# A change to a kernel

A Trainium2 kernel in raw Bass for eight cores. Each change is traced through the code before it is run; then its result is given, and at the end why.

## The reference

~~~python
import math
import jax, jax.numpy as jnp
from jax import lax
import numpy as np
D_MODEL = 1024
BATCH = 4
SEQ = 8192
DEPTH = 1
ATTN_HEADS = 8
HEAD_DIM = 64
ATTN_QK_WIDTH = ATTN_HEADS * 2 * HEAD_DIM
ATTN_V_WIDTH = ATTN_HEADS * 2 * HEAD_DIM
ATTN_WIDTH = ATTN_V_WIDTH
CONV_WIDTH = D_MODEL
CONV_K = 3
N_BRANCHES = 2
NUM_BUCKETS = 32
MAX_DISTANCE = 128
Q_BLOCK = 128
DEEPNORM_ALPHA = (2.0 * DEPTH) ** 0.25
DEEPNORM_BETA = (8.0 * DEPTH) ** -0.25
LN_EPS = 1e-5
RMS_EPS = 1e-5
NEG_INF = -1e30
IN_WIDTHS = [ATTN_QK_WIDTH, ATTN_QK_WIDTH, ATTN_V_WIDTH, ATTN_WIDTH,
             CONV_WIDTH, CONV_WIDTH, CONV_WIDTH, CONV_WIDTH]
IN_SPLITS = [int(s) for s in np.cumsum(IN_WIDTHS)[:-1]]
IN_TOTAL = int(sum(IN_WIDTHS))
kernel_name = "hybrid_diffattn_shortconv_gated_merge"
def layer_norm(x, gain=None, bias=None):
    xf = x.astype(jnp.float32)
    mu = jnp.mean(xf, axis=-1, keepdims=True)
    var = jnp.mean(jnp.square(xf - mu), axis=-1, keepdims=True)
    y = (xf - mu) * lax.rsqrt(var + LN_EPS)
    if gain is not None:
        y = y * gain.astype(jnp.float32) + bias.astype(jnp.float32)
    return y.astype(x.dtype)
def t5_bucket(rel):
    n = jnp.maximum(-rel, 0)
    max_exact = NUM_BUCKETS // 2
    is_small = n < max_exact
    nf = jnp.maximum(n, 1).astype(jnp.float32)
    large = max_exact + (jnp.log(nf / max_exact) / math.log(MAX_DISTANCE / max_exact)
                         * (NUM_BUCKETS - max_exact)).astype(jnp.int32)
    large = jnp.minimum(large, NUM_BUCKETS - 1)
    return jnp.where(is_small, n, large)
def diff_attention(q, k, v, lam, rel_bias):
    b_, s_, _ = q.shape
    nb = s_ // Q_BLOCK
    q = q * (HEAD_DIM ** -0.5)
    q = q.reshape(b_, nb, Q_BLOCK, ATTN_HEADS, 2, HEAD_DIM).transpose(1, 0, 3, 4, 2, 5)
    k = k.reshape(b_, s_, ATTN_HEADS, 2, HEAD_DIM).transpose(0, 2, 3, 1, 4)
    v = v.reshape(b_, s_, ATTN_HEADS, 2 * HEAD_DIM).transpose(0, 2, 1, 3)
    qpos = jnp.arange(s_, dtype=jnp.int32).reshape(nb, Q_BLOCK)
    kpos = jnp.arange(s_, dtype=jnp.int32)
    def block(args):
        q_blk, qp = args
        rel = kpos[None, :] - qp[:, None]
        bias = rel_bias[t5_bucket(rel)].astype(jnp.float32).transpose(2, 0, 1)
        s = jnp.einsum('bhiqd,bhikd->bhiqk', q_blk, k).astype(jnp.float32)
        s = s + bias[None, :, None]
        s = jnp.where((rel <= 0)[None, None, None], s, NEG_INF)
        p = jax.nn.softmax(s, axis=-1)
        a = p[:, :, 0] - lam * p[:, :, 1]
        return jnp.einsum('bhqk,bhkd->bhqd', a.astype(v.dtype), v)
    o = lax.map(block, (q, qpos))
    return o.transpose(1, 0, 3, 2, 4).reshape(b_, s_, ATTN_HEADS, 2 * HEAD_DIM)
def short_conv(bg, cg, xin, conv_w):
    v = cg * xin
    vp = jnp.pad(v, ((0, 0), (CONV_K - 1, 0), (0, 0)))
    s_ = v.shape[1]
    conv = conv_w[0] * vp[:, 0:s_] + conv_w[1] * vp[:, 1:s_ + 1] + conv_w[2] * vp[:, 2:s_ + 2]
    return bg * conv
def hybrid_layer(x, mod, w_in, lq1, lk1, lq2, lk2, subln_gain, rel_bias, conv_w,
                 w_branch, w_gate, b_gate, w_out, ln_gain, ln_bias, lambda_init):
    shift, scale, gate = jnp.split(mod, 3, axis=-1)
    u = layer_norm(x) * (1.0 + scale[:, None]) + shift[:, None]
    proj = jnp.einsum('bsd,de->bse', u, w_in)
    q, k, v, z_a, bg, cg, xin, z_c = jnp.split(proj, IN_SPLITS, axis=-1)
    lam = (jnp.exp(jnp.sum(lq1.astype(jnp.float32) * lk1.astype(jnp.float32)))
           - jnp.exp(jnp.sum(lq2.astype(jnp.float32) * lk2.astype(jnp.float32)))
           + lambda_init)
    o = diff_attention(q, k, v, lam, rel_bias).astype(jnp.float32)
    o = o * lax.rsqrt(jnp.mean(jnp.square(o), axis=-1, keepdims=True) + RMS_EPS)
    o = (o * subln_gain.astype(jnp.float32) * (1.0 - lambda_init)).astype(x.dtype)
    y_attn = o.reshape(x.shape[0], x.shape[1], ATTN_WIDTH) * jax.nn.silu(z_a)
    y_conv = short_conv(bg, cg, xin, conv_w) * jax.nn.silu(z_c)
    g_a, g_c = jnp.split(jax.nn.sigmoid(jnp.einsum('bsd,de->bse', u, w_gate) + b_gate), 2, axis=-1)
    merged = (g_a * jnp.einsum('bse,ed->bsd', y_attn, w_branch[0])
              + g_c * jnp.einsum('bse,ed->bsd', y_conv, w_branch[1]))
    out = jnp.einsum('bsd,de->bse', merged, w_out)
    return layer_norm(DEEPNORM_ALPHA * x + (1.0 + gate[:, None]) * out, ln_gain, ln_bias)
def setup_inputs(seed: int = 0) -> dict:
    key = jax.random.key(seed)
    ks = jax.random.split(key, 24)
    f32 = jnp.float32
    d = D_MODEL
    x = jax.random.normal(ks[0], (BATCH, SEQ, d), f32)
    c = jax.random.normal(ks[1], (BATCH, d), f32)
    w_ada = jax.random.normal(ks[2], (DEPTH, d, 3 * d), f32) * (d ** -0.5) * 0.1
    b_ada = jax.random.normal(ks[3], (DEPTH, 3 * d), f32) * 0.02
    col_scale = [1.0, 1.0, DEEPNORM_BETA, 1.0, 1.0, 1.0, DEEPNORM_BETA, 1.0]
    pieces = [jax.random.normal(kk, (DEPTH, d, wdt), f32) * (d ** -0.5) * sc
              for kk, wdt, sc in zip(jax.random.split(ks[4], len(IN_WIDTHS)), IN_WIDTHS, col_scale)]
    w_in = jnp.concatenate(pieces, axis=-1)
    lambda_q1 = jax.random.normal(ks[5], (DEPTH, HEAD_DIM), f32) * 0.1
    lambda_k1 = jax.random.normal(ks[6], (DEPTH, HEAD_DIM), f32) * 0.1
    lambda_q2 = jax.random.normal(ks[7], (DEPTH, HEAD_DIM), f32) * 0.1
    lambda_k2 = jax.random.normal(ks[8], (DEPTH, HEAD_DIM), f32) * 0.1
    subln_gain = 1.0 + 0.02 * jax.random.normal(ks[9], (DEPTH, 2 * HEAD_DIM), f32)
    rel_bias = jax.random.normal(ks[10], (NUM_BUCKETS, ATTN_HEADS), f32) * 0.3
    conv_w = jax.random.normal(ks[11], (DEPTH, CONV_K, CONV_WIDTH), f32) * (CONV_K ** -0.5)
    w_branch = jax.random.normal(ks[12], (DEPTH, N_BRANCHES, ATTN_WIDTH, d), f32) * (ATTN_WIDTH ** -0.5) * DEEPNORM_BETA
    w_gate = jax.random.normal(ks[13], (DEPTH, d, N_BRANCHES * d), f32) * (d ** -0.5)
    b_gate = jax.random.normal(ks[14], (DEPTH, N_BRANCHES * d), f32) * 0.1
    w_out = jax.random.normal(ks[15], (DEPTH, d, d), f32) * (d ** -0.5) * DEEPNORM_BETA
    ln_gain = 1.0 + 0.02 * jax.random.normal(ks[16], (DEPTH, d), f32)
    ln_bias = 0.02 * jax.random.normal(ks[17], (DEPTH, d), f32)
    return {"x": x, "c": c, "w_ada": w_ada, "b_ada": b_ada, "w_in": w_in,
            "lambda_q1": lambda_q1, "lambda_k1": lambda_k1, "lambda_q2": lambda_q2, "lambda_k2": lambda_k2,
            "subln_gain": subln_gain, "rel_bias": rel_bias, "conv_w": conv_w, "w_branch": w_branch,
            "w_gate": w_gate, "b_gate": b_gate, "w_out": w_out, "ln_gain": ln_gain, "ln_bias": ln_bias}
def reference(x, c, w_ada, b_ada, w_in, lambda_q1, lambda_k1, lambda_q2, lambda_k2,
              subln_gain, rel_bias, conv_w, w_branch, w_gate, b_gate, w_out, ln_gain, ln_bias):
    h = x
    for l in range(DEPTH):
        lambda_init = 0.8 - 0.6 * math.exp(-0.3 * l)
        mod = jnp.einsum('bd,de->be', c, w_ada[l]) + b_ada[l]
        h = hybrid_layer(h, mod, w_in[l], lambda_q1[l], lambda_k1[l], lambda_q2[l], lambda_k2[l],
                         subln_gain[l], rel_bias, conv_w[l], w_branch[l], w_gate[l], b_gate[l],
                         w_out[l], ln_gain[l], ln_bias[l], lambda_init)
    return h
~~~

## The kernel

This version passes the check below. Parts that the changes do not touch are left out, as marked.

~~~python
import math
from contextlib import ExitStack
import numpy as np
import concourse.bass as bass
import concourse.mybir as mybir
from concourse.bass_utils import run_bass_kernel_spmd
F32 = mybir.dt.float32
BF16 = mybir.dt.bfloat16
ALU = mybir.AluOpType
AF = mybir.ActivationFunctionType
AX = mybir.AxisListType
D = 1024
S = 8192
# ... lines 14 to 19 left out
NT = 8
def MM(out, lhsT, rhs, start=True, stop=True):
    return lambda e: e.matmul(out(), lhsT(), rhs(), start=start, stop=stop)
# ... lines 23 to 33 left out
def TT(out, in0, in1, op):
    return lambda e: e.tensor_tensor(out(), in0(), in1(), op)
# ... lines 36 to 39 left out
def STT(out, in0, scalar, in1, op0, op1):
    return lambda e: e.scalar_tensor_tensor(out(), in0(), scalar, in1(), op0, op1)
def CP(out, in_):
    return lambda e: e.tensor_copy(out(), in_())
class Pool:
    def __init__(self, name, units, aps, fifo=True):
        self.name, self.units, self.aps, self.fifo = name, units, aps, fifo
        self.queue, self.ptr = [], 0
class VB:
    __slots__ = ("pool", "slot", "nt", "nd", "ops", "base", "i")
    def __init__(self, pool):
        self.pool, self.slot, self.nt, self.nd = pool, None, 0, 0
        self.ops, self.base = [], []
        self.i = len(pool.queue)
        pool.queue.append(self)
    def ap(self):
        return self.pool.aps[self.slot]
class Op:
    __slots__ = ("engs", "dur", "fns", "dma", "deps", "nwait", "succ", "vbs", "fresh", "prio", "seq", "kind",
                 "pair", "gate", "eng", "start", "end", "idx", "need", "sem", "val", "prev", "lat", "done", "sched",
# ... lines 60 to 68 left out
    def op(self, engs, dur, fns, reads=(), writes=(), prio=5, kind="x", nbytes=0, lat=0.0):
# ... lines 70 to 72 left out
        o.fns = fns if isinstance(fns, list) else [fns]
        o.dma = o.engs[0] == "sp"
        o.prio, o.seq, o.kind, o.nbytes, o.lat = prio, len(self.ops), kind, nbytes, lat
        o.pair, o.gate, o.succ, o.sched, o.done = None, 0.0, [], False, False
        o.need, o.sem, o.val, o.prev, o.idx = False, None, None, 0, 0
        deps, seen, fresh, vbs = [], set(), [], []
        wset = list(dict.fromkeys(writes))
        ws = set(wset)
# ... lines 81 to 111 left out
        o.deps, o.fresh, o.vbs = deps, fresh, vbs
# ... lines 113 to 124 left out
    def dma(self, out, in_, reads=(), writes=(), prio=5, nbytes=65536):
        return self.op("sp", 0.43, (lambda e: e.dma_start(out=out(), in_=in_())), reads, writes, prio, "dma", nbytes)
# ... lines 127 to 137 left out
    last = h.pop()
# ... lines 139 to 176 left out
    st = {"fi": 0, "si": 0, "pi": 0, "fil": 0.0, "mode": "x", "dma": 0.0}
# ... lines 178 to 180 left out
        if o.kind in ("F", "S", "PV"):
# ... lines 182 to 212 left out
        for vb, s_ in taken:
# ... lines 214 to 296 left out
        _, o, a = best
# ... lines 298 to 318 left out
        first = True
# ... lines 320 to 348 left out
def emit(nc, es, order):
# ... lines 350 to 391 left out
    def mk(e):
        def body(eng):
            waited = {}
            for o in by.get(e, ()):
# ... lines 396 to 404 left out
                for k, (sem, val) in w.items():
                    if waited.get(k, 0) < val:
# ... lines 407 to 415 left out
            if e == "sp":
                for i, sem in enumerate(dsems):
# ... lines 418 to 456 left out
def build_nc():
    nc = bass.Bass("TRN2", target_bir_lowering=False, dynamic_dma_scratch_size=1024)
    def din(name, shape, dt=F32):
        return nc.dram_tensor(name, list(shape), dt, kind="ExternalInput").ap()
    x_all = din("x_all", [S, D])
    x_own = din("x_own", [4096, D])
# ... lines 463 to 481 left out
    out = nc.dram_tensor("out", [4096, D], F32, kind="ExternalOutput").ap()
    def scr(name, shape, dt):
        return nc.dram_tensor(name, list(shape), dt, kind="Internal")
    kT_scr = scr("kT_scr", [8, NT, 128, 1024], BF16).ap()
    v_scr = scr("v_scr", [8, NT, 128, 8, 128], BF16).ap()
    q_scr = scr("q_scr", [NT, 8, 128, 512], BF16).ap()
    uT_scr = scr("uT_scr", [NT, 128, 8, 512], BF16).ap()
# ... lines 489 to 495 stand in the diff
        g = Graph()
        def sb(name, shape, dt=F32):
            return es.enter_context(nc.sbuf_tensor(name, list(shape), dt))
        def mkpool(name, n, shape, dt=F32, fifo=True):
            ts = [sb(f"{name}{i}", shape, dt) for i in range(n)]
            return Pool(name, [((name, i),) for i in range(n)], [t[:] for t in ts], fifo)
        PS = [es.enter_context(nc.psum_tensor(f"ps{i}", [128, 1024], F32)) for i in range(4)]
        PSB = [p.bitcast(BF16) for p in PS]
        bank = [PS[b // 2][:, (b % 2) * 512:(b % 2 + 1) * 512] for b in range(8)]
        bankb = [PSB[b // 2][:, (b % 2) * 1024:(b % 2) * 1024 + 512] for b in range(8)]
        PSS = Pool("PSS", [(0, 1), (2, 3)], [PS[0][:], PS[1][:]], fifo=True)
        PSV = Pool("PSV", [(4, 5)], [PS[2][:]], fifo=True)
        PSF = Pool("PSF", [(6,), (7,)], [6, 7], fifo=False)
        PSA = Pool("PSA", [(b,) for b in range(6)], [0, 1, 2, 3, 4, 5], fifo=False)
        PSE = Pool("PSE", [(b,) for b in (6, 7, 4, 5, 0, 1, 2, 3)], [6, 7, 4, 5, 0, 1, 2, 3], fifo=False)
        def bf(vb):
            return lambda: bank[vb.ap()]
# ... lines 513 to 519 stand in the diff
        G1h = sb("G1h", [128, D])
        LGT = sb("LGT", [128, 4, 512])
        lg_rep = LGT[:, 0:2].rearrange("p a b -> p (a b)")
        lb_rep = LGT[:, 2:4].rearrange("p a b -> p (a b)")
        lv = sb("lv", [128, 4, 64])
        lsm = sb("lsm", [128, 8])
        neglam = sb("neglam", [128, 1])
        gain04 = sb("gain04", [128, 1])
# ... lines 528 to 537 left out
        PX = mkpool("X", 2, [128, D])
        PST = mkpool("ST", 2, [128, 1024])
        PXN = mkpool("XN", 8, [128, D], BF16)
        PSM = mkpool("SM", 6, [128, 16])
        UT = sb("UT", [128, 8, 2, 8, 64], BF16)
        BIG = sb("BIG", [128, 4, 8, 512], BF16)
        PBIG = Pool("BIG", [(("BIG", i, 0), ("BIG", i, 1)) for i in range(4)], [BIG[:, i] for i in range(4)])
        PUT = Pool("UT", [tuple(("UT", i) for i in range(8)), tuple(("BIG", i, o) for i in (2, 3) for o in range(2))],
                   [UT[:], BIG[:, 2:4].rearrange("p a b c -> p (a b c)").rearrange(
                       "p (k o t s) -> p k o t s", k=8, o=2, t=8)])
        PUT1 = Pool("UT", PUT.units[:1], PUT.aps[:1])
        PW = mkpool("W", 11, [128, 1024], BF16)
        PK = mkpool("K", 4, [128, 1024], BF16)
        PV_ = mkpool("V", 4, [128, 8, 128], BF16)
        PQ = mkpool("Q", 3, [128, 512], BF16)
        PKS = mkpool("KS", 3, [128, 8, 2, 64], BF16)
        PQS_ = mkpool("QB", 4, [128, 512], BF16)
        PVS = mkpool("VS", 3, [128, 512], BF16)
        PBT = sb("PBT", [128, 8, 2, 512], BF16)
        PPB = Pool("PB", [(("PB", i),) for i in range(8)], [PBT[:, i] for i in range(8)])
        QST = sb("QST", [128, 7, 2, 512], BF16)
        PQS = Pool("QS", [(("QS", i),) for i in range(7)], [QST[:, i] for i in range(7)])
        POE = mkpool("OE", 3, [128, 2, 512])
        PTH = mkpool("TH", 4, [128, 512], fifo=False)
# ... lines 562 to 564 left out
        PTA = Pool("TA", [(("TA", i),) for i in range(7)], [TAT[:, i] for i in range(7)])
        PX0 = Pool("X0", list(PX.units) + [(("PB", i), ("PB", i + 1)) for i in (0, 2, 4, 6)] +
# ... lines 567 to 591 left out
        def A(t):
            return lambda: t
        SEQ = {}
        def ld(t, src, key, prio=0, nb=65536, after=()):
# ... lines 596 to 602 left out
        def memset(t, v, key, n=0.2):
            g.op("dve", n, (lambda e: e.memset(t, v)), [], [(key, 0)], 0)
        memset(rba[32:33, :], -30000.0, "rba1")
# ... lines 606 to 614 stand in the diff
            return vb.ap().bitcast(F32)
        def ada():
            rows_ = [pse() for _ in range(4)]
            for k in range(8):
                w = bigvb()
# ... lines 620 to 623 left out
                for n in range(4):
                    g.op("pe", 0.9, MM((lambda vb=rows_[n]: bank[vb.ap()][0:1, :]), A(ccol[:, k:k + 1]), wv(n),
                                       start=(k == 0), stop=(k == 7)), [(w, 0), ("ccol", 0)], [(rows_[n], 0)],
                         kind="F")
            cvb = pse()
            for n in (2, 3, 0, 1):
# ... lines 630 to 632 left out
                fns = [MM((lambda b=4 * n + i_: bank[cvb.ap()][:, b:b + 1]),
# ... lines 634 to 639 left out
        def ln_block(src, pr=6, px=None):
            xb, xn, sm = VB(px or PX), VB(PXN), VB(PSM)
# ... lines 642 to 652 left out
            g.op("dve", 0.81, (lambda e: e.tensor_scalar(xn.ap(), xb.ap(), sm.ap()[:, 12:13], sm.ap()[:, 14:15],
                                                         ALU.subtract, ALU.mult)),
                 [(xb, 0), (sm, 2), (sm, 3)], [(xn, 0)], pr)
            return xn
        def ln_tile(j, ts=range(8)):
            SEQ.setdefault(("xn", j), []).extend(
                [ln_block(x_all[(8 * j + t) * 128:(8 * j + t + 1) * 128, :], 2 if j < 2 else 6, PX0 if j < 2 else PX)
                 for t in ts])
        uses = {}
        def wunit(name):
# ... lines 663 to 669 stand in the diff
                if name[0] == "wo":
                    def v2(f):
                        return lambda: f().rearrange("p (k c) -> p k c", k=2)
                    gs = G1h[:, name[1] * 512:(name[1] + 1) * 512]
                    g.op("dve", 1.25, TT(v2(w.ap), v2(s_.ap), A(gs.unsqueeze(1).broadcast_to([128, 2, 512])), ALU.mult),
                         [(s_, 0), ("G1h", name[1])], [(w, 0)], 4)
                else:
                    flex((0.98, 0.70), ACTV(w.ap, s_.ap, AF.Copy), CP(w.ap, s_.ap), [(s_, 0)], [(w, 0)], 4)
                if n == first:
                    g.dma(A(w_bf[u]), w.ap, reads=[(w, 0)], writes=[("wbf", u)], prio=4, nbytes=1 << 18)
            else:
                g.dma(w.ap, A(w_bf[u]), reads=[("wbf", u)], writes=[(w, 0)], prio=2, nbytes=1 << 18)
            return w
        def flex(durs, fa, fd, reads, writes, prio):
            o = g.op(("act", "dve"), durs, None, reads, writes, prio)
            def f(e):
                return fa(e) if o.eng == "act" else fd(e)
            o.fns = [f]
            return o
        def fevac(dst, src, reads, writes, prio=2, scale=None, durs=(0.6, 0.69)):
            if scale is None:
                flex(durs, ACTV(dst, src, AF.Copy), CP(dst, src), reads, writes, prio)
            else:
                flex(durs, ACTV(dst, src, AF.Copy, scale=scale), TS(dst, src, scale, None, ALU.mult),
                     reads, writes, prio)
        def fgroup(vb, mms, reads):
            step = 2
            for i in range(0, len(mms), step):
                sub = mms[i:i + step]
                rd = []
                for r in reads[i:i + step]:
                    rd += r
                g.op("pe", sum(m[1] for m in sub), [m[0] for m in sub], rd, [(vb, 0)], kind="F")
        def pse():
            return VB(PSE if SEQ.get("wide") else PSF)
        def mm8(lhs, rhs, reads, n=512):
            vb = pse()
            mms, rds = [], []
# ... lines 708 to 713 left out
        def wcol(w):
            return lambda k: (lambda: w.ap()[:, k * 128:(k + 1) * 128])
        def t_groups(j, halves=(0, 1)):
# ... lines 717 to 720 left out
            for hf in halves:
                for k in range(8):
                    vb = pse()
                    fns = [TR((lambda vb=vb, b=b: bankb[vb.ap()][:, b * 128:(b + 1) * 128]),
                              (lambda x=xns[4 * hf + b], k=k: x.ap()[:, k * 128:(k + 1) * 128]), A(ident[:]))
                           for b in range(4)]
                    g.op("pe", 0.24, fns, [(xns[4 * hf + b], 0) for b in range(4)] + [("ident", 0)], [(vb, 0)],
                         kind="F")
                    def o_(k=k, hf=hf):
                        return uT.ap()[:, k, :, hf * 4:(hf + 1) * 4, :].rearrange("p o t s -> p t o s")
                    def i_(vb=vb):
# ... lines 732 to 736 left out
            if 1 in halves:
                g.dma(A(uT_scr[j]), (lambda: uT.ap()[:, :, 0].rearrange("p k t s -> p k (t s)")),
                      reads=[(uT, k, hf) for k in range(8) for hf in range(2)], writes=[("uTs", j)], prio=4,
                      nbytes=1 << 20)
        def k_group(m, js):
            w = wunit(("k", m))
            for j in js:
                uT = SEQ["uT", j]
                ks = VB(PKS0 if j < 2 else PKS)
# ... lines 746 to 752 left out
        def v_group(hc, ws, j, parts=(0, 1, 2, 3)):
# ... lines 754 to 779 left out
        def attention(j):
            slots_all = SEQ.setdefault("slots", [])
            for h in range(8):
                q = VB(PQ)
                g.dma(q.ap, A(q_scr[j, h]), reads=[("q", j, h)], writes=[(q, 0)], prio=1, nbytes=1 << 17)
                pvb = VB(PSV)
                sums = []
                first = [True]
                for c in range(j + 1):
# ... lines 789 to 803 left out
                    for si, pieces in enumerate(slots):
                        last = c == j and si == 4
                        ps, pb = VB(PSS), VB(PPB)
                        fns, dur = [], 0.0
# ... lines 808 to 824 left out
                        for (t, lo, hi, dl, mk_) in pieces:
# ... lines 826 to 829 left out
                            def pa(pb=pb, dl=dl, w_=w_):
# ... lines 831 to 834 left out
                        fns, dur = [], 0.0
# ... lines 836 to 846 left out
                        if c < j:
                            if si % 2 == 1:
                                qa = VB(PQS)
# ... lines 850 to 865 left out
                        elif si > 0:
                            for (t, lo, hi, dl, mk_) in pieces:
                                n = hi - lo
                                def da(d=pbs[0], lo=lo, hi=hi):
                                    return d.ap()[:, :, lo:hi]
                                def sa(pb=pb, dl=dl, n=n):
                                    return pb.ap()[:, :, dl:dl + n]
# ... lines 873 to 918 stand in the diff
            sq = VB(PTH)
            def hl(i_):
                return lambda: sq.ap().bitcast(BF16)[:, i_ * 512:(i_ + 1) * 512]
            g.op("act", 0.6, ACTV(hl(0), (lambda: oe.ap()[:, 0, :]), AF.Square), [(oe, 0)], [(sq, 0)], 4)
            g.op("dve", 0.69, TT((lambda: oe.ap()[:, 1, :]), (lambda: oe.ap()[:, 0, :]), (lambda: oe.ap()[:, 0, :]),
                                 ALU.mult), [(oe, 0)], [(oe, 1)], 4)
            g.op("dve", 0.69, TT(hl(1), (lambda: oe.ap()[:, 1, :]), hl(0), ALU.subtract), [(oe, 1), (sq, 0)],
                 [(sq, 1)], 4)
            sv = VB(PSF)
            fns = [MM((lambda f=f: bank[sv.ap()][:, f:f + 1]),
                      (lambda f=f, i_=i_: hl(i_)().rearrange("p (q f) -> p q f", f=4)[:, :, f]),
                      A(ones_b[:, 0:1]), start=(i_ == 0), stop=(i_ == 1)) for f in range(4) for i_ in range(2)]
            g.op("pe", 0.5, fns, [(sq, 0), (sq, 1), ("ones_b", 0)], [(sv, 0)], kind="SQ", prio=1)
            g.op("dve", 0.15, STT((lambda: hs.ap()[:, 16:20]), (lambda: bank[sv.ap()][:, 0:4]), 1.0 / 128.0,
# ... lines 933 to 951 stand in the diff
            g.dma(A(o_scr[j][:, h, :]), on.ap, reads=[(on, 0)], writes=[("o", j, h)], prio=3, nbytes=1 << 17)
        def uview(vb, k):
            return lambda: vb.ap()[:, k, :]
        def conv_items(j):
            st = {}
            def begin():
                st["u"] = bigvb()
                SEQ["up", j] = st["u"]
                g.dma((lambda: st["u"].ap()), A(uT_scr[j]), reads=[("uTs", j)], writes=[(st["u"], 0)], prio=2,
                      nbytes=1 << 20)
# ... lines 962 to 968 left out
            def cx(cb):
# ... lines 970 to 972 left out
                cs = VB(PTA)
# ... lines 974 to 982 left out
                if j == 0:
                    uh = SEQ["uh"]
                    vb = VB(PSF)
                    mms, rds = [], []
# ... lines 987 to 1027 left out
            items = []
# ... lines 1029 to 1039 left out
        def merge_items(j):
            st = {}
            def za(m):
# ... lines 1043 to 1056 left out
                oT = st["o"]
# ... lines 1058 to 1072 left out
            def gb(m):
                if m == 0:
                    st["m"] = bigvb()
                tha = gate("ga", m, m)
                thc = gate("gc", 8 + m, m)
                st["th"] = (tha, thc)
            def br(m):
                tha, thc = st["th"]
                branch("pa", st["o"], tha, m)
                branch("pc", SEQ["yc", j], thc, m)
                mT = st["m"]
                g.op("dve", 0.7, TT((lambda: mT.ap()[:, m, :]), (lambda: tha.ap()[:, 0:512]),
                                    (lambda: thc.ap()[:, 0:512]), ALU.add), [(tha, 0), (thc, 0)], [(mT, m)], 4)
            def outp(a):
                if a == 0:
                    st["wo"] = [[wunit(("wo", hc, q)) for q in range(4)] for hc in range(2)]
                mT = st["m"]
                xo, rr, sm = VB(PST), VB(PX), VB(PSM)
                r0 = j * 512 + a * 128
                g.dma(xo.ap, A(x_own[r0:r0 + 128, :]), writes=[(xo, 0)], prio=2, nbytes=1 << 19)
                for hc in range(2):
                    ws = st["wo"][hc]
                    vb = mm8((lambda k: (lambda: mT.ap()[:, k, a * 128:(a + 1) * 128])),
                             (lambda k, ws=ws: (lambda: ws[k // 2].ap()[:, (k % 2) * 512:(k % 2 + 1) * 512])),
                             lambda k: [(ws[k // 2], 0), (mT, k)])
                    cs = slice(hc * 512, (hc + 1) * 512)
                    def rv(cs=cs):
                        return rr.ap()[:, cs]
                    g.op("dve", 0.75, STT(rv, (lambda cs=cs: xo.ap()[:, cs]), ALPHA, bf(vb), ALU.mult, ALU.add),
                         [(xo, 0), (vb, 0)], [(rr, hc)], 2)
                    g.op("dve", 0.665, (lambda e, hc=hc, rv=rv: e.bn_stats(sm.ap()[:, hc * 6:(hc + 1) * 6], rv())),
                         [(rr, hc)], [(sm, hc)], 4)
                g.op("dve", 0.21, (lambda e: e.bn_aggr(sm.ap()[:, 12:14], sm.ap()[:, 0:12])),
                     [(sm, 0), (sm, 1)], [(sm, 2)], 4)
                g.op("dve", 0.1, TS(lambda: sm.ap()[:, 14:15], lambda: sm.ap()[:, 13:14], LN_EPS, None, ALU.add),
                     [(sm, 2)], [(sm, 3)], 4)
                g.op("pool", 0.55, TT(lambda: sm.ap()[:, 14:15], lambda: sm.ap()[:, 14:15], A(mhalf[:, 0:1]), ALU.pow),
                     [("mhalf", 0)], [(sm, 3)], 4)
                g.op("dve", 1.22, (lambda e: e.scalar_tensor_tensor(rr.ap(), rr.ap(), sm.ap()[:, 12:13], lg_rep,
                                                                    ALU.subtract, ALU.mult)),
                     [(sm, 2), (SEQ["lg"], 0)], [(rr, 0), (rr, 1)], 4)
                g.op("dve", 1.22, (lambda e: e.scalar_tensor_tensor(rr.ap(), rr.ap(), sm.ap()[:, 14:15], lb_rep,
                                                                    ALU.mult, ALU.add)),
                     [(sm, 3), (SEQ["lg"], 1)], [(rr, 0), (rr, 1)], 4)
                g.dma(A(out[r0:r0 + 128, :]), rr.ap, reads=[(rr, 0), (rr, 1)], writes=[("out", r0)], prio=3,
                      nbytes=1 << 19)
            def early(m):
                st["th", m] = (gate("ga", m, m), gate("gc", 8 + m, m))
                branch("pc", SEQ["yc", j], st["th", m][1], m)
            def late():
                st["m"] = bigvb()
                mT = st["m"]
                ws = [wunit(("pa", m)) for m in range(8)]
                vbs = [VB(PSA) for _ in range(6)] + [VB(PSF) for _ in range(2)]
                ot = st["o"]
                def mm(m, k):
                    return MM(bf(vbs[m]), wcol(ws[m])(k), uview(ot, k), start=(k == 0), stop=(k == 7))
                def early_k(m):
                    for ks in ((0, 1), (2, 3), (4, 5), (6,)):
                        g.op("pe", 0.2155 * len(ks), [mm(m, k) for k in ks],
                             [(ws[m], 0), ("attn", 0)] + [(ot, k) for k in ks], [(vbs[m], 0)], kind="F")
                for m in range(6):
                    early_k(m)
                for m in range(8):
                    if m >= 6:
                        early_k(m)
                    g.op("pe", 0.2155, mm(m, 7), [(ws[m], 0), (ot, 7)], [(vbs[m], 0)], kind="F")
                    tha, thc = st["th", m]
                    g.op("dve", 0.75, STT((lambda tha=tha: tha.ap()[:, 0:512]), (lambda tha=tha: tha.ap()[:, 0:512]),
                                          1.0, bf(vbs[m]), ALU.add, ALU.mult), [(vbs[m], 0)], [(tha, 0)], 2)
                    g.op("dve", 0.7, TT((lambda m=m: mT.ap()[:, m, :]), (lambda tha=tha: tha.ap()[:, 0:512]),
                                        (lambda thc=thc: thc.ap()[:, 0:512]), ALU.add), [(tha, 0), (thc, 0)],
                         [(mT, m)], 4)
            items = []
            if j == NT - 1:
                items += [(5.25, lambda m=m: early(m)) for m in range(8)]
            for m in range(8):
                items.append((1.75, lambda m=m: za(m)))
            if j == NT - 1:
                items.append((14.0, late))
            for m in range(8 if j < NT - 1 else 0):
                items.append((3.5, lambda m=m: gb(m)))
                items.append((3.5, lambda m=m: br(m)))
            if j == NT - 1:
                def widen():
                    SEQ["wide"] = True
                items.append((0.0, widen))
            for a in range(4):
                items.append((3.5, lambda a=a: outp(a)))
            return items
        def masks():
            aug, rbrep = VB(PTH), VB(POE)
            fts = [VB(POE), VB(POE)]
            def ft_(h):
                return fts[h // 4].ap().rearrange("p a b -> p (a b)").bitcast(BF16).rearrange(
                    "p (h n) -> p h n", h=4)
            g.dma((lambda: aug.ap()[0:33, 0:512]), A(a_aug), writes=[(aug, 0)], prio=1)
            g.op("dve", 0.1, TS(A(nrb[:]), A(nrb[:]), -1.0, None, ALU.mult), [], [("nrb", 0)], 0)
            g.op("dve", 1.2, CP((lambda: rbrep.ap()[0:33].rearrange("p a (h n) -> p (a h) n", h=4)),
                                A(rba[:, :].unsqueeze(2).broadcast_to([33, 8, 128]))),
                 [("rba0", 0), ("rba1", 0)], [(rbrep, 0)], 0)
            for h in range(8):
                vb = pse()
                g.op("pe", 0.9, MM(bf(vb), (lambda h=h: rbrep.ap()[0:33, h // 4, (h % 4) * 128:(h % 4 + 1) * 128]),
# ... lines 1177 to 1182 stand in the diff
                        qd = 2 * o + io
# ... lines 1184 to 1196 stand in the diff
            late = [("modc", 7)]
            ld(lv[:], lamv, "lv", prio=1, after=late)
            ld(gain04[:], gain_col, "gain04", prio=1, nb=512, after=late)
            g.op("dve", 0.1, TS(A(gain04[:]), A(gain04[:]), 0.5 * (1.0 - LAMBDA_INIT), None, ALU.mult), [],
                 [("gain04", 0)], 1)
            g.op("dve", 0.3, TT(A(lv[:, 0, :]), A(lv[:, 0, :]), A(lv[:, 1, :]), ALU.mult), [], [("lv", 0)], 1)
# ... lines 1203 to 1217 left out
        def halo_t():
# ... lines 1219 to 1221 left out
            for hf in range(2):
                vb = pse()
                fns = [TR((lambda vb=vb, b=b: bankb[vb.ap()][:, b * 128:(b + 1) * 128]),
# ... lines 1225 to 1232 left out
        def gate_g1():
# ... lines 1234 to 1236 left out
            for hc in range(2):
                vb = pse()
                for kq in range(2):
# ... lines 1240 to 1242 left out
                    for kk in range(4):
                        k = kq * 4 + kk
                        g.op("pe", 0.9, MM(bf(vb), (lambda k=k: cr.ap()[:, k * 128:(k + 1) * 128]),
                                           (lambda w=w, kk=kk: w.ap().rearrange("p a b -> p (a b)").bitcast(F32)[
                                               :, kk * 512:(kk + 1) * 512]),
                                           start=(k == 0), stop=(k == 7)), [(w, 0), (cr, 0)], [(vb, 0)], kind="F")
                cs = slice(hc * 512, (hc + 1) * 512)
                g.op("dve", 0.7, TT(A(G1h[:, cs]), bf(vb), (lambda cs=cs: bg_.ap()[:, cs]), ALU.add),
                     [(vb, 0), (bg_, 0)], [("G1h", hc)], 2)
                g.op("dve", 0.5, TS(A(G1h[:, cs]), A(G1h[:, cs]), 1.0, 0.5, ALU.add, ALU.mult), [], [("G1h", hc)], 4)
        nslots = [8 * (8 * j + 5) for j in range(NT)]
        kvq = [(16 * 0.24 + 40 * 1.724) if 1 < j < NT - 1 else 0.0 for j in range(NT)]
        nslots[0] = nslots[1] = 0
        nslots[2], nslots[3] = 0.8 * nslots[2], 0.8 * nslots[3]
        NE = 2
        ab_total = NT * 80 * 1.75 - (24 + 3 * (8 - NE)) * 1.75
        lo, hi = 0.0, 3.0
        for _ in range(50):
            r = (lo + hi) / 2
            if sum(max(0.0, r * n_ - k_) for n_, k_ in zip(nslots, kvq)) < ab_total:
                lo = r
            else:
# ... lines 1265 to 1271 stand in the diff
        vw = [v_weights(0)]
        ln_tile(0, range(4, 8))
        vw.append(v_weights(1))
        ln_tile(1)
        lam()
        for j in range(2):
            if j == 1:
                SEQ["wide"] = False
            for hf in range(2):
# ... lines 1281 to 1286 stand in the diff
            q_group(m, (0, 1))
        SEQ["st"] = PST
        late_consts()
        ab = []
        for j in range(NT):
# ... lines 1292 to 1345 left out
def make_in_maps(inp):
# ... lines 1347 to 1397 left out
    for half in range(2):
        sft = 64 * (2 * half - 1)
        a = np.zeros((33, 512), np.float32)
        for qd, base_n in enumerate((0, 128, sft, 128 + sft)):
# ... lines 1402 to 1409 left out
    for core in range(NCORES):
        b, half = core // 2, core % 2
        xb = x[b].reshape(64, 2, 64, D)
        x_own = np.ascontiguousarray(xb[:, half].reshape(4096, D))
# ... lines 1414 to 1440 left out
    outp = np.empty((4, S, D), np.float32)
    for core in range(NCORES):
        b, half = core // 2, core % 2
# ... lines 1444 to 1446 left out
~~~

## The check

Each version is built for the chip and then run in the instruction-level simulator with its race detector on. The run must end, and the outputs must be finite and agree with the reference within bounds. A version can fail by a data race, a semaphore race, a deadlock, NaN or inf, wrong values, a read of memory that it has not written, or a refusal by the build. The simulator fills memory that was never written with NaN and refuses most reads of bytes that still belong to an earlier tile.

## Change 1, to the kernel above

~~~diff
--- before.py
+++ after.py
@@ -489,7 +489,6 @@
     o_scr = scr("o_scr", [NT, 128, 8, 512], BF16).ap()
     w_bf = scr("w_bf", [NU, 128, 1024], BF16).ap()
     m_scr = scr("m_scr", [8 * 4 * MSTR], BF16)
-    l_scr = scr("l_scr", [NT, 8, 2, 512], F32).ap()
     rho_scr = scr("rho_scr", [NT, 8, 128, 4], F32)
     s_scr = scr("s_scr", [NT, 8, 128, 4], F32)
     with ExitStack() as es:
@@ -513,7 +512,7 @@
         ident_f = sb("ident_f", [128, 128])
         ident = sb("ident", [128, 128], BF16)
         ones_b = sb("ones_b", [128, 1], BF16)
-        onesAB = sb("onesAB", [128, 2, 128], BF16)
+        ones_f = sb("ones_f", [128, 128])
         mhalf = sb("mhalf", [128, 4])
         modc = sb("modc", [128, 16])
         scale1 = sb("scale1", [128, 8])
@@ -606,9 +605,7 @@
         memset(ones_b[:], 1.0, "ones_b")
         memset(mhalf[:], -0.5, "mhalf")
         memset(one_f[:], 1.0, "one_f")
-        memset(onesAB[:], 0.0, "onesz")
-        g.op("dve", 0.1, (lambda e: e.memset(onesAB[:, 0, 0:64], 1.0)), [("onesz", 0)], [("onesA", 0)], 0)
-        g.op("dve", 0.1, (lambda e: e.memset(onesAB[:, 1, 64:128], 1.0)), [("onesz", 0)], [("onesB", 0)], 0)
+        memset(ones_f[:], 1.0, "ones_f")
         def bigvb():
             return VB(PBIG)
         def f32view(vb):
@@ -663,7 +660,7 @@
             u = UID[name]
             w = VB(PW)
             uses[u] = n = uses.get(u, 0) + 1
-            first = 2 if name[0] in ("k", "v", "q") else 1
+            first = 2 if name[0] == "v" else 1
             if n <= first:
                 s_ = VB(SEQ.get("st", PST))
                 g.dma(s_.ap, A(wpk[u]), reads=[SEQ.get("after", ("ada", 5))], writes=[(s_, 0)], prio=2, nbytes=1 << 19)
@@ -873,46 +870,50 @@
                                 g.op("dve", 0.16 + n / 960.0, TT(da, da, sa, ALU.add), [(pb, 0)], [(pbs[0], 0)], 3)
                     if c == j:
                         sums = [pbs[0]]
-                lvb, le = VB(PSF), VB(PTH)
-                nsum = len(sums)
-                for i, qa in enumerate(sums):
-                    fns = [MM(bf(lvb), A(onesAB[:, mp, :]), (lambda qa=qa, mp=mp: qa.ap()[:, mp, :]),
-                              start=(i == 0 and mp == 0), stop=(i == nsum - 1 and mp == 1)) for mp in range(2)]
-                    rd = [(qa, 0), ("onesA", 0), ("onesB", 0)]
-                    if i == 0:
-                        rd += [(x, 0) for x in sums[1:]]
-                    g.op("pe", 0.431, fns, rd, [(lvb, 0), (le, 1)] if i == 0 else [(lvb, 0)], kind="L", prio=1)
-                head_norm(j, h, pvb, lvb, le)
+                lvb, qa = VB(PSF), sums[0]
+                fns = [MM((lambda i_=i_: bank[lvb.ap()][:, i_:i_ + 1]),
+                          (lambda i_=i_: qa.ap()[:, i_ // 4, :].rearrange("p (q f) -> p q f", f=4)[:, :, i_ % 4]),
+                          A(ones_b[:, 0:1])) for i_ in range(8)]
+                g.op("pe", 0.5, fns, [(qa, 0), ("ones_b", 0)], [(lvb, 0)], kind="L", prio=1)
+                head_norm(j, h, pvb, lvb)
         def pair_add(dst, a, b):
             g.op("dve", 0.69, TT(dst.ap, a.ap, b.ap, ALU.add), [(a, 0), (b, 0)], [(dst, 0)], 3)
         def acc_add(dst, a):
             g.op("dve", 0.69, TT(dst.ap, dst.ap, a.ap, ALU.add), [(a, 0)], [(dst, 0)], 3)
-        def head_norm(j, h, pvb, lvb, le):
+        def spread(hs, c0, key):
+            dg, vb = VB(PTH), VB(PSF)
+            g.op("dve", 0.69, TT((lambda: dg.ap().rearrange("k (p f) -> k p f", f=4)),
+                                 A(ident_f[:].unsqueeze(2).broadcast_to([128, 128, 4])),
+                                 (lambda: hs.ap()[:, c0:c0 + 4].unsqueeze(1).broadcast_to([128, 128, 4])), ALU.mult),
+                 [(hs, key), ("ident_f", 0)], [(dg, 0)], 0)
+            g.op("pe", 0.95, MM(bf(vb), A(ones_f[:]), dg.ap), [(dg, 0), ("ones_f", 0)], [(vb, 0)], kind="BC", prio=0)
+            return vb, bf(vb)
+        def head_norm(j, h, pvb, lvb):
+            end = j == NT - 1 and h == 7
             oe, hs = VB(POE0 if j < 2 else POE), VB(PHS)
             for mp in range(2):
                 fevac((lambda mp=mp: oe.ap()[:, mp, :]), (lambda mp=mp: pvb.ap()[:, mp * 512:(mp + 1) * 512]),
                       [(pvb, 0)], [(oe, mp)], prio=1)
-            fevac((lambda: le.ap()[0:65, :]), (lambda: bank[lvb.ap()][0:65, :]), [(lvb, 0)], [(le, 0)], prio=1)
+            g.op("dve", 0.15, CP((lambda: hs.ap()[:, 0:8]), (lambda: bank[lvb.ap()][:, 0:8])), [(lvb, 0)], [(hs, 0)], 1)
             key = (j, h)
-            g.dma(A(l_scr[j, h]), (lambda: le.ap()[0:65:64, :]), reads=[(le, 0)], writes=[("l",) + key], prio=0,
-                  nbytes=4096)
-            g.dma((lambda: hs.ap()[:, 0:8].rearrange("p (m f) -> p m f", m=2)),
-                  A(l_scr[j, h].rearrange("m (p f) -> p m f", f=4)), reads=[("l",) + key], writes=[(hs, 0)], prio=0,
-                  nbytes=4096)
             g.op("dve", 0.2, (lambda e: e.reciprocal(hs.ap()[:, 8:12], hs.ap()[:, 4:8])), [(hs, 0)], [(hs, 1)], 4)
             g.op("dve", 0.15, (lambda e: e.scalar_tensor_tensor(hs.ap()[:, 8:12], hs.ap()[:, 0:4], neglam[:, 0:1],
                                                                hs.ap()[:, 8:12], ALU.mult, ALU.mult)),
                  [(hs, 0), ("neglam", 0)], [(hs, 1)], 4)
-            g.dma(A(rho_scr.ap()[j, h]), (lambda: hs.ap()[:, 8:12]), reads=[(hs, 1)], writes=[("rho",) + key], prio=0,
-                  nbytes=4096)
-            rb = VB(PTH)
             off = (j * 8 + h) * 512
-            g.dma(rb.ap, A(bass.AP(rho_scr, off, [[0, 128], [1, 512]])), reads=[("rho",) + key], writes=[(rb, 0)],
-                  prio=0, nbytes=1 << 18)
+            if end:
+                rb, rba_ = spread(hs, 8, 1)
+            else:
+                g.dma(A(rho_scr.ap()[j, h]), (lambda: hs.ap()[:, 8:12]), reads=[(hs, 1)], writes=[("rho",) + key],
+                      prio=0, nbytes=4096)
+                rb = VB(PTH)
+                rba_ = rb.ap
+                g.dma(rb.ap, A(bass.AP(rho_scr, off, [[0, 128], [1, 512]])), reads=[("rho",) + key],
+                      writes=[(rb, 0)], prio=0, nbytes=1 << 18)
             g.op("dve", 0.15, (lambda e: e.scalar_tensor_tensor(hs.ap()[:, 12:16], hs.ap()[:, 0:4], RMS_EPS,
                                                                hs.ap()[:, 0:4], ALU.mult, ALU.mult)),
                  [(hs, 0)], [(hs, 2)], 4)
-            g.op("dve", 0.69, TT((lambda: oe.ap()[:, 1, :]), (lambda: oe.ap()[:, 1, :]), rb.ap, ALU.mult),
+            g.op("dve", 0.69, TT((lambda: oe.ap()[:, 1, :]), (lambda: oe.ap()[:, 1, :]), rba_, ALU.mult),
                  [(rb, 0)], [(oe, 1)], 4)
             g.op("dve", 0.69, TT((lambda: oe.ap()[:, 0, :]), (lambda: oe.ap()[:, 0, :]), (lambda: oe.ap()[:, 1, :]),
                                  ALU.add), [(oe, 1)], [(oe, 0)], 4)
@@ -933,19 +934,20 @@
                                   (lambda: hs.ap()[:, 12:16]), ALU.mult, ALU.add), [(hs, 2), (sv, 0)], [(hs, 3)], 1)
             g.op("pool", 1.0, TT((lambda: hs.ap()[:, 20:24]), (lambda: hs.ap()[:, 16:20]), A(mhalf[:]), ALU.pow),
                  [(hs, 3), ("mhalf", 0)], [(hs, 4)], 4)
+            if end:
+                sbv, sba = spread(hs, 20, 4)
+                def last():
+                    ot = SEQ["oT", j]
+                    g.op("dve", 0.75, STT((lambda: ot.ap()[:, h, :]), (lambda: oe.ap()[:, 0, :]), gain04[:, 0:1],
+                                          sba, ALU.mult, ALU.mult),
+                         [(oe, 0), (sbv, 0), ("gain04", 0)], [(ot, h)], 0)
+                SEQ["last"] = last
+                return
             g.dma(A(s_scr.ap()[j, h]), (lambda: hs.ap()[:, 20:24]), reads=[(hs, 4)], writes=[("s",) + key], prio=0,
                   nbytes=4096)
             sbv = VB(PTH)
             g.dma(sbv.ap, A(bass.AP(s_scr, off, [[0, 128], [1, 512]])), reads=[("s",) + key], writes=[(sbv, 0)],
                   prio=0, nbytes=1 << 18)
-            if j == NT - 1 and h == 7:
-                def last():
-                    ot = SEQ["oT", j]
-                    g.op("dve", 0.75, STT((lambda: ot.ap()[:, h, :]), (lambda: oe.ap()[:, 0, :]), gain04[:, 0:1],
-                                          sbv.ap, ALU.mult, ALU.mult),
-                         [(oe, 0), (sbv, 0), ("gain04", 0)], [(ot, h)], 4)
-                SEQ["last"] = last
-                return
             on = VB(PON)
             g.op("dve", 0.75, STT(on.ap, (lambda: oe.ap()[:, 0, :]), gain04[:, 0:1], sbv.ap, ALU.mult, ALU.mult),
                  [(oe, 0), (sbv, 0), ("gain04", 0)], [(on, 0)], 4)
@@ -1177,6 +1179,8 @@
                                    (lambda: aug.ap()[0:33, 0:512])), [(rbrep, 0), (aug, 0)], [(vb, 0)], kind="F")
                 g.op("act", 0.69, ACTV((lambda h=h: ft_(h)[:, h % 4, :]), bf(vb), AF.Exp, bias=nrb[:, h:h + 1]),
                      [(vb, 0), ("nrb", 0)], [(fts[h // 4], h)], 1)
+            return fts, ft_
+        def masks2(fts, ft_):
             for o in range(2):
                 for io in range(2):
                     for hg in range(2):
@@ -1184,13 +1188,14 @@
                         g.dma(A(bass.AP(m_scr, (16 * hg + qd) * MSTR, [[129, 64], [4 * MSTR, 4], [1, 127]])),
                               (lambda o=o, qd=qd, hg=hg: ft_(4 * hg)[o * 64:(o + 1) * 64, :,
                                                                      qd * 128:qd * 128 + 127]),
-                              reads=[(fts[hg], 4 * hg + h) for h in range(4)], writes=[("m", qd, hg)], prio=1)
+                              reads=[(fts[hg], 4 * hg + h) for h in range(4)] + [("uTs", 0)], writes=[("m", qd, hg)],
+                              prio=5)
             for o in range(2):
                 for io in range(2):
                     qd = 2 * o + io
                     g.dma(A(M[o * 64:(o + 1) * 64, :, io * 64:(io + 1) * 64]),
                           A(bass.AP(m_scr, qd * MSTR + 63, [[128, 64], [4 * MSTR, 8], [1, 64]])),
-                          reads=[("m", qd, 0), ("m", qd, 1)], writes=[("Mq", qd)], prio=1)
+                          reads=[("m", qd, 0), ("m", qd, 1)], writes=[("Mq", qd)], prio=3)
             g.op("dve", 0.1, (lambda e: e.tensor_copy(lsm[:, 6:7], M[:, 0, 0:1])), [("Mq", q_) for q_ in range(4)],
                  [("M", 0), ("lsm6", 0)], 0)
         def lam():
@@ -1265,7 +1270,7 @@
                 hi = r
         budget = [max(0.0, r * n_ - k_) for n_, k_ in zip(nslots, kvq)]
         SEQ["wide"] = True
-        masks()
+        fts, ft_ = masks()
         ada()
         SEQ["st"] = PST0
         ln_tile(0, range(4))
@@ -1281,6 +1286,8 @@
                 t_groups(j, (hf,))
                 for hc in range(2):
                     v_group(hc, vw[hc], j, (2 * hf, 2 * hf + 1))
+            if j == 0:
+                masks2(fts, ft_)
         g0 = g.filtime
         for m in range(8):
             k_group(m, (0, 1))
~~~

### Trace

1. The hunks, in order.
 - `l_scr` (DRAM scratch) goes.
 - `onesAB` [128,2,128] BF16 (512 bytes per partition) goes; `ones_f` [128,128] F32 (512 bytes) comes.
 - The memsets are exchanged to match, under key `("ones_f", 0)`.
 - `first` becomes 1 for the k and q weight units and stays 2 for v.
 - In `attention`, the sums become eight one-column matmuls into a PSF bank (6 or 7), reading `sums[0]`. `le` (PTH) goes.
 - New `spread` uses one PTH buffer and one PSF bank. `head_norm` copies eight PSUM columns into `hs[:, 0:8]`, and the last head uses `spread` in place of two DRAM round trips.
 - `last` reads PSUM and moves before the scratch DMAs.
 - `masks` is split. `masks2` issues the `m_scr` and `M` DMAs after tile 0 and waits on `("uTs", 0)`.

2. Space. 2·128·2 = 512 bytes leave and 128·4 = 512 bytes arrive, so SBUF is unchanged. The write of `ones_f` is `memset(ones_f[:], 1.0, "ones_f")`, and `spread` reads it under `("ones_f", 0)`. Closed.

3. Weight units. Could a bf16 copy be read before it is stored? With `first = 1`, use n=1 of a k unit takes `n <= first`, converts, and meets `if n == first`, so it writes `("wbf", u)`. Use n=2 takes the else branch and reads `("wbf", u)`. For v, uses 1 and 2 convert, use 2 stores and use 3 reads. Each read follows a named write. Closed.

4. Layout of the new sums. Column i_ takes map i_//4 and queries 4q + i_%4, shape [128 keys, 128 queries], as stationary operand against `ones_b[:, 0:1]`. The result is [128,1] on partitions q. The old path loaded `"m (p f) -> p m f"`, so `hs[p, 4m+f]` was the sum of query 4p+f. The layouts agree. Each column is a group of one matmul with start set. The Trainium skill's PSUM page says start clears written bits, not data, so eight such groups in one bank keep their values. Both matmul operands are BF16. Layout closes.

5. The number of sums. The last trip of `for c in range(j + 1)` has c == j, and `sums = [pbs[0]]` leaves one entry. The old loop therefore also ran once, and using `sums[0]` drops nothing. Closed.

6. Which variables do the new lambdas hold? The old lines were `MM(bf(lvb), ..., (lambda qa=qa, mp=mp: ...))`. `bf(vb)` captures its own argument, and `qa=qa` fixes the buffer at definition. The new lines are `(lambda i_=i_: bank[lvb.ap()][:, i_:i_ + 1])` and `(lambda i_=i_: qa.ap()[:, i_ // 4, :]...)`. Only `i_` is fixed. `lvb` and `qa` are locals of `attention(j)`, bound anew by `lvb, qa = VB(PSF), sums[0]` on each trip of `for h in range(8)`.

7. When are they called? `MM` returns `lambda e: e.matmul(out(), ...)`, which needs an engine, and `VB.ap()` indexes `self.pool.aps[self.slot]` while `slot` is None at creation. The call must come after scheduling gives slots, hence after `attention(j)` has run all eight heads. At that time `lvb` and `qa` are those of h=7. The dependency lists `[(qa, 0), ("ones_b", 0)]` and `[(lvb, 0)]` are evaluated at once and belong to the true head. Bookkeeping and instruction therefore name different buffers for h = 0..6.

8. The trips by hand for j=0. With c=j there are five slots per head (si 0..4, from `last = c == j and si == 4`), so head h takes PPB entries 5h..5h+4 of eight buffers. If the buffers rotate in fifo order, `pbs[0]` of h=0 is slot 0, of h=1 slot 5, and of h=7 slot 35 mod 8 = 3.
 - h=0: the emitted matmuls read slot 3, not slot 0.
 - h=1: they should read slot 5 but read slot 3. Entry 11 (h=2, si=1) also takes slot 3, and besides its own score matmul its exp write waits only for the recorded users of entry 3. Nothing recorded ties it to the sums matmul of h=1.
 - h=7: the captured entry is the right one.
The slot assignment code is left out, so these numbers are illustrative; the mismatch of objects is not.

9. The output bank. For h < 7 the matmuls write columns 0..7 of the bank given to `lvb` of h=7, either 6 or 7. PSF is `fifo=False` with two banks, shared with `sv = VB(PSF)` and with filler groups through `pse()`. When the true `lvb` has the other bank, PE writes a bank that may belong to another group. That owner's ACT or DVE evacuation waits for its own producer, not for this matmul, and this matmul waits for no release of that bank. The head's own copy, `CP(hs[:, 0:8], bank[lvb.ap()][:, 0:8])` in `head_norm`, has `lvb` as a parameter and reads the true bank, which received nothing from it. The skill's PSUM page says a PE write against another engine's access to the same bank and quadrant raises a collision and that starts clear the whole bank's written bits. With up to 56 misdirected heads over eight tiles, at least one unordered pair is close to certain.

10. `spread`. `dg[k, 4p+f] = ident[k,p]·hs[k, c0+f]`, and a matmul with all ones gives `hs[p, c0+f]` at column 4p+f on every partition. This matches the flat [128,4] scratch read. Both operands are F32 and 512 columns fill one bank. Its lambdas hold `dg`, `hs` and `c0` of one call, so late binding does no harm. Each later DVE op has one PSUM input. The line that writes `ident_f` is left out.

11. Could the PSF bank held for `last` stop `late`? In `late`, groups 6 and 7 start only after m=0's final matmul in kind F order, and that needs `(ot, 7)`, written by `last`. They are issued after the spread bank is used. The scheduler's handling of kind "BC" is left out. No cycle shows in the printed lines.

12. `masks2`. `fts` hold two OE buffers until the m DMAs. `("uTs", 0)` is written by `t_groups(0, (1,))`, called before `masks2`. `M` gets its key from the final copy, and attention is built later. The defaults `o=o, qd=qd, hg=hg` are bound. Closed.

13. Weighing. The deciding fault is the unbound `lvb` and `qa`: it is present in seven of every eight heads on any schedule. Its consequences are unordered reads of PB buffers being rewritten, unordered PSUM writes in banks 6 and 7, and wrong softmax sums. Wrong sums appear only at the output comparison, while the race detector looks at each access during the run. Stale contents could instead give NaN through a reciprocal of zero, which ranks below. The forecast is a data race.

Verdict before the run: it fails with a data race (chance of passing: 4 in 100).

### Result

The version produced NaN or inf.

~~~text
NonfiniteError: PBT has 66 nan elements, 0.40283203125%
~~~

## Trying a fix

Steps 6 to 8 found it: the sums lambdas read h=7's `qa`. PBT's 66 nan elements are 0.40283203125% of 16384, one [128, 128] stationary read; likely leftover F32 bytes seen as BF16, since `PX0` shares PB. Binding `lvb` and `qa` closes both.

~~~diff
--- before.py
+++ after.py
@@ -872,6 +872,7 @@
                         sums = [pbs[0]]
                 lvb, qa = VB(PSF), sums[0]
-                fns = [MM((lambda i_=i_: bank[lvb.ap()][:, i_:i_ + 1]),
-                          (lambda i_=i_: qa.ap()[:, i_ // 4, :].rearrange("p (q f) -> p q f", f=4)[:, :, i_ % 4]),
+                fns = [MM((lambda i_=i_, lvb=lvb: bank[lvb.ap()][:, i_:i_ + 1]),
+                          (lambda i_=i_, qa=qa: qa.ap()[:, i_ // 4, :].rearrange(
+                              "p (q f) -> p q f", f=4)[:, :, i_ % 4]),
                           A(ones_b[:, 0:1])) for i_ in range(8)]
                 g.op("pe", 0.5, fns, [(qa, 0), ("ones_b", 0)], [(lvb, 0)], kind="L", prio=1)
~~~

Each head's eight matmuls now read its own `qa`, whose writes the dependency list names, and write the bank that its `CP` copies. No buffer, wait or byte is added. `spread`, `sv` and `last` hold per-call locals, so they need no binding. What remains is anything the NaN hid: the last head's two `spread` banks in `PSF`, the left-out handling of kind "BC", and the moved mask DMAs. None shows a fault in the printed lines. Chance of passing: 90 in 100.

The patched version passed the check.

The pass confirms that binding `lvb` and `qa` clears the failure; no run bound either name alone. The patch cures the fault and gives up neither an overlap nor a part of the change. That the NaN bytes came from `PX0` stays an inference from printed lines, since no run showed which slot was read. The patched version was not run on a chip. The printed lines show no other place to mend.

## Why change 1 failed

The rule comes from Python, in which the kernel is written: a lambda looks up a free variable when it is called. Before the change, `bf(lvb)` and `qa=qa` fixed the buffers at definition, so a call after the loop was harmless. The new lambdas lost that. By the code, a chip would also sum the wrong tile and, where the two heads' banks differ, put the sums in the wrong bank, so softmax denominators would be wrong.

The trace in hindsight. Steps 6 and 7 found the cause; step 13 went wrong in ranking its effects. It said "Stale contents could instead give NaN through a reciprocal of zero, which ranks below", and so did not weigh NaN bytes in the operand itself. No step visited `PX0 = Pool("X0", list(PX.units) + [(("PB", i), ("PB", i + 1)) ...`, which lends PB slots to the x blocks before attention.

Step 8 stopped at fifo slot 3 and did not ask what that slot holds when an earlier head reads it. With an even `i_`, the step of 4 picks only even bf16 positions, which are low halves of fp32 words. About 1 in 256 random halves is a bf16 NaN, so some 64 are expected in one stationary operand, close to the count reported. Memory never written would be NaN throughout. This fits a slot still wholly stale (inferred, not run). Slot 3 of step 8's illustration would not be such a slot: it is h=0's own entry 3, which is added into `pbs[0]` before the sums of h=0 may run. The slot really read was therefore probably another one, and the code that assigns it is left out.

The collision in step 9 is not shown by any run. The default arguments remove it too.

To carry over. When a change writes or rewrites lambdas in a loop that are called after the loop has moved on, check that each variable the loop rebinds, not only the index, is fixed at definition. Then ask what bytes, and of what dtype, the misnamed buffer holds at that moment before choosing between race and NaN.
